# A change to a kernel

A Trainium2 kernel in raw Bass. Each change is traced through the code before it is run; then its result is given, and at the end why.

## The inputs

From the reference program:

~~~python
D_MODEL = 1024
BATCH = 1
SEQ = 1024
DEPTH = 1
N_META = 16
ATTN_WIDTH = D_MODEL // 2
SSM_WIDTH = D_MODEL - ATTN_WIDTH
N_ATTN_HEADS = 4
QK_DIM = ATTN_WIDTH // N_ATTN_HEADS // 2
V_DIM = 2 * QK_DIM
ROT_DIM = QK_DIM // 4
ROPE_THETA = 500000.0
SSM_GROUP = 16
N_SSM_GROUPS = SSM_WIDTH // SSM_GROUP
SSM_STATE = 64
D_FF = -(-8 * D_MODEL // (3 * 256)) * 256
Q_BLOCK = 128
EPS = 1e-6
QK_COLS = N_ATTN_HEADS * QK_DIM
V_COLS = N_ATTN_HEADS * V_DIM
IN_COLS = 4 * QK_COLS + V_COLS + SSM_WIDTH
_first_inputs = first_inputs
_narrow_inputs = first_inputs
D_PLE = 256
RET_HEAD_DIM = 128
RET_WIDTH = D_MODEL // 2
RET_HEADS = RET_WIDTH // RET_HEAD_DIM
RET_CHUNK = 128
RWKV_HEAD_DIM = 64
RWKV_WIDTH = D_MODEL - RET_WIDTH
RWKV_HEADS = RWKV_WIDTH // RWKV_HEAD_DIM
DECAY_LORA = 64
AAA_LORA = 64
GATE_LORA = 128
D_FF_2 = ((8 * D_MODEL + 3 * 256 - 1) // (3 * 256)) * 256
RET_COLS = 4 * RET_WIDTH
RWKV_COLS = 3 * RWKV_WIDTH + DECAY_LORA + AAA_LORA + GATE_LORA
def setup_inputs(seed=0):
    out = dict(first_inputs(seed))
    for name, value in second_inputs(seed + 1).items():
        if name != "x":
            out[name + "_2"] = value
    return out
def setup_inputs(seed=0):
    import zlib
    import numpy as np
    out = dict(_drawn_inputs(seed))
    spreads = {}
    factors = {}
    for name, (base, spread) in spreads.items():
        noise = np.random.default_rng([zlib.crc32(name.encode()), seed]).standard_normal(out[name].shape)
        drawn = base * np.exp(spread * noise) if base else spread * noise
        out[name] = __import__('jax').numpy.asarray(drawn.astype(out[name].dtype))
    for name, factor in factors.items():
        out[name] = (out[name] * factor).astype(out[name].dtype)
    return out
~~~

## The kernel

This version passes the check below. Parts that the changes do not touch are left out, as marked.

~~~python
import math
from contextlib import ExitStack
import numpy as np
import concourse.bass as bass
from concourse import mybir
F32, F32R, BF16 = mybir.dt.float32, mybir.dt.float32r, mybir.dt.bfloat16
ACT = mybir.ActivationFunctionType
ALU = mybir.AluOpType
X_AXIS = mybir.AxisListType.X
MUL, ADD, SUB = ALU.mult, ALU.add, ALU.subtract
P = 128
D = 1024
T = 1024
META = 16
L = META + T
KT = D // P
NT = T // P
BANK = 512
FF = 2816
FT = FF // P
EPS = 1e-6
HEADS, QK, VD = 4, 64, 128
ROT, THETA = QK // 4, 500000.0
LAM_INIT = 0.8 - 0.6 * math.exp(-0.3 * 0)
GROUPS, SG, SN = 32, 16, 64
OCT = 8
NOCT = L // OCT
BLOCKS, RUN = 10, NOCT // 10
PAIRS = GROUPS // 2
GB = 8
LAGS = OCT + 1
RH, RD = 4, 128
WH, WN = 8, 64
CH = 64
RW_TILES = 14
RW_ORDER = (12, 13) + tuple(range(12))
SLOTS = 6
U_SSM, U_V, U_QK, U_GLU, U_OUT = 0, 4, 8, 16, 18
# ... lines 39 to 48 left out
AT_W = AT_ACT + 2 * KT * L * 4
AT_CONST = AT_W + 2 * SLOTS * 4096
ARENA = AT_CONST + 7168
# ... lines 52 to 54 left out
    def post(self, ins, sem):
        ins.then_inc(sem, 1)
        self.given[sem.name] = self.given.get(sem.name, 0) + 1
        return self.given[sem.name]
    def give(self, ins, sem):
        self.eng.wait_ge(sem, self.post(ins, sem))
# ... lines 61 to 63 left out
def build(nc, t):
    place = lambda name, shape, dt, at: nc.alloc_sbuf_tensor_at(name, shape, dt, offset=at)
# ... lines 66 to 73 left out
    ones = place("ones", [P, P], F32, AT_CONST + 512)
# ... lines 75 to 79 left out
    eps_col = small[:, 255:256]
    ps = nc.alloc_psum_tensor("ps", [P, 8, BANK], F32)
# ... lines 82 to 86 left out
    AT_MIX = AT_KEEP + 4352
    AT_HEADS = ARENA + 33408
    AT_PROJ = AT_HEADS + 39168
    AT_OUT = AT_PROJ + 10496
    NEAR = META + BANK
# ... lines 92 to 100 left out
    w_hi_made, w_ready, unit_done = sem("w_hi_made"), sem("w_ready"), sem("unit_done")
    act_step, dve_step = sem("act_step"), sem("dve_step")
# ... lines 103 to 113 left out
    acts, ws = (act_hi, act_lo), (w_hi, w_lo)
# ... lines 115 to 123 left out
    FAR = [("u", m, s) for m in range(4) for s in (0, 2)] + [("u", m, 1) for m in range(4)] + [("v", i, 1) for i in range(HALF, NT)] + [("qk", m, 1) for m in range(8)]
    FAR_U = 12
    FAR_PIECES = sum(1 if s == 2 else 4 for _, _, s in FAR) + 1
# ... lines 127 to 136 left out
    def far_done(n):
        kind, m, _ = FAR[n]
# ... lines 139 to 143 left out
    TB, TG, TQ = 8, 4, 2
    u_in = place("u_in", [P, GROUPS, NOCT], F32, ARENA)
    xs = place("xs", [P, 2, PAIRS, NOCT + 1], F32, ARENA + 16640)
    tables_at = {}
    at = AT_HEADS
    for name, shape in (("ssm_vec", [P, 3, PAIRS]), ("wv", [P, 24, PAIRS]), ("b_t", [P, 2, PAIRS, SG]), ("c_t", [P, 2, PAIRS, SG]), ("c_n", [P, 2, PAIRS, SG]),
                        ("bb", [P, 2, PAIRS, SG]), ("pw", [P, 2, PAIRS, LAGS]), ("d_t", [P, PAIRS, SG]), ("ca", [P, 2, 2, TQ, LAGS, SG]),
                        ("cab", [P, 2, TQ * LAGS * SG]), ("g_t", [P, 2, 2, TQ, OCT, SG]), ("g_tmp", [P, 2, TQ * OCT * SG]), ("gt_out", [P, 2, TQ, 2, P]),
                        ("kd", [SG, TG, 2 * P])):
        tables_at[name] = place(f"{name}_s", shape, F32, at)
# ... lines 154 to 166 stand in the diff
    m_t = place("m_t", [P, TG, P], F32, AT_OUT + 4384)
    factors_ready = sem("factors_ready")
    ssm_landed = sem("ssm_landed")
    ca_ready, tables_stored, g_ready, g_turned, gt_ready = sem("ca_ready"), sem("tables_stored"), sem("g_ready"), sem("g_turned"), sem("gt_ready")
    kd_psum, kd_ready, ssm_s, ssm_x, ssm_scanned = (
        sem("kd_psum"), sem("kd_ready"), sem("ssm_s"), sem("ssm_x"), sem("ssm_scanned"))
    tab_landed = sem("tab_landed")
    y_psum, y_kept, y_landed = sem("y_psum"), sem("y_kept"), sem("y_landed")
    def attention_tiles(h, at):
        pairs, keys, tiles = 2 - h, META + BANK * (h + 1), HALF * (h + 1) + 1
        tiles_at = {}
        for name, shape, dt in (("q_pair", [P, pairs, 2, BANK], F32), ("k_pair", [P, pairs, 2, keys], F32), ("v_pair", [P, pairs, tiles, 2 * VD], F32),
                                ("e_br", [P, 2, 2, keys], F32), ("a_t", [P, tiles, P], F32), ("o_n", [P, 2, VD], F32), ("o_sq", [P, VD], BF16)):
# ... lines 180 to 187 left out
    o_normed, o_turned, o_hi, o_lo = sem("o_normed"), sem("o_turned"), sem("o_hi"), sem("o_lo")
    qk_landed, v_landed = sem("qk_landed"), sem("v_landed")
    HEAD_UNITS = HEADS * HALF
    ATT_STEPS = 1 + 4 * (HEAD_UNITS + 1)
# ... lines 192 to 201 left out
    def score_rows(h, u, br):
        n = (unit_of(h, u)[1] + 1) * P + META
# ... lines 204 to 215 stand in the diff
        sem("y_hi"), sem("y_lo"), sem("glu_psum"), sem("glu_sig"), sem("glu_sq"), sem("glu_sum"), sem("glu_root"),
        sem("glu_prod"), sem("glu_hi"), sem("glu_lo"))
# ... lines 218 to 333 left out
        sem(f"rw_{name}") for name in ("mm", "dve", "act", "pool", "norm", "turn", "rooted")]
    prep_mm, prep_dve, prep_act, prep_pool, prep_landed, gg_landed = (
        sem("prep_mm"), sem("prep_dve"), sem("prep_act"), sem("prep_pool"), sem("prep_landed"), sem("gg_landed"))
    rw_landed, pool_step, mix_hi, mix_lo = sem("rw_landed"), sem("pool_step"), sem("mix_hi"), sem("mix_lo")
# ... lines 338 to 369 left out
                [ff_unit(f, kind, m)] if part == 0 else [] for kind, m, part in FF_CHUNKS]
# ... lines 371 to 378 stand in the diff
                    + token_starts(range(U_PLE, U_PLE + 10)) + [[]] * NORM_STEPS)
    def spread(total, n):
        return [total * (k + 1) // n - total * k // n for k in range(n)]
    def fills(norm, proj, rest):
# ... lines 383 to 411 stand in the diff
                EVENTS[phase].append(("dense", len(ORDER)))
            done += n
        assert done == len(dense) and len(mix) == len(FILLS[phase])
    ORDER += [(1, u) for chunk in dense_starts for u in chunk]
    AT = {key: pos for pos, key in enumerate(ORDER)}
# ... lines 417 to 419 left out
    def _(sp):
        for pos, (_, u) in enumerate(ORDER):
            if pos >= SLOTS:
                sp.wait_ge(unit_done, pos - SLOTS + 1)
            sp.dma_start(w_raw[:, pos % SLOTS], t["weights"][u]).then_inc(w_landed[pos % SLOTS], 16)
    @block.gpsimd
    def _(pool):
        made = [0]
        def split_to(n):
            for pos in range(made[0], min(n, len(ORDER))):
                s = pos % SLOTS
                raw = w_raw[:, s]
                pool.wait_ge(w_landed[s], 16 * (pos // SLOTS + 1))
                pool.tensor_tensor(w_hi[:, s], raw, ones[:, 0:1].to_broadcast([P, 1024]), MUL).then_inc(w_hi_made, 1)
                pool.wait_ge(w_hi_made, pos + 1)
                pool.tensor_tensor(w_lo[:, s], raw, w_hi[:, s].bitcast(F32), SUB).then_inc(w_ready, 1)
                made[0] = pos + 1
        pool_given = {}
        def give(ins, sem, value=None):
            ins.then_inc(sem, 1)
            pool_given[sem.name] = pool_given.get(sem.name, 0) + 1
            assert value in (None, pool_given[sem.name])
            pool.wait_ge(sem, pool_given[sem.name])
        def mul(out, a, b, sem=pool_step, value=None, op=MUL):
            give(pool.tensor_tensor(out, a, b, op), sem, value)
# ... lines 445 to 489 left out
        def input_factors(b):
# ... lines 491 to 497 left out
            mul(second, back(1), inp(1))
            mul(g_t[:, b % 2, 0], first, second, op=SUB)
# ... lines 500 to 511 stand in the diff
            for side, started in EVENTS[phase]:
                split_to(started + 4)
# ... lines 514 to 517 left out
    def _(act):
        tally = Tally(act)
        give, post, take = tally.give, tally.post, tally.take
        loads = [0, 0, 0]
        stores = [0, 0, 0]
        def fn(out, in_, func, **kw):
            return act.activation(out, in_, func, **kw)
# ... lines 525 to 528 left out
        def load_row(c, n, into=row):
            g, rows, r0, _ = tiles_of(c)[n]
# ... lines 531 to 540 left out
        def spills_landed(*slots):
            for r in slots:
                act.wait_ge(spilled[r], 16 * spills[r])
# ... lines 544 to 601 left out
        def project_far():
            act.wait_ge(rope_done, ROPES)
            act.dma_start(rope[:, :, 0:BANK], t["rope"][:, :, NEAR:L]).then_inc(const_landed, 16)
            for n, (kind, m, s) in enumerate(FAR):
                if kind == "qk" and m >= 2:
                    store_far(m - 2)
                if s != 2:
# ... lines 609 to 614 stand in the diff
                    c0, c1 = SPANS[s]
                    o0, o1 = {0: (META // OCT, NEAR // OCT), 1: (0, BANK // OCT), 2: (0, META // OCT)}[s]
                    src = ps[:, n % 2, 0:c1 - c0].rearrange("p (c s) -> p c s", s=OCT)
                    give(fn(u_t[:, m % 2, :, o0:o1].rearrange("p s c -> p c s"), src, ACT.Copy), proj_kept)
                    if s:
                        first, last = (0, NEAR // OCT) if s == 2 else (NEAR // OCT, NOCT)
                        spill(t["u_scratch"][m][:, :, first:last], u_t[:, m % 2, :, 0:last - first], m % 2)
                elif kind == "v":
                    spills_landed(0)
                    act.wait_ge(*far_done(n))
# ... lines 625 to 634 stand in the diff
                    give(fn(qk_raw[:, m % 2, 0:BANK], ps[:, 0, :], ACT.Copy, scale=QK ** -0.5 if m < 4 else 1.0), proj_kept)
# ... lines 636 to 642 left out
        def load_ssm():
            for dst, name in ((ssm_vec[:, :, :], "ssm_vec"), (b_t[:, :, :, :], "ssm_b"), (c_t[:, :, :, :], "ssm_c"),
                              (glu_vec, "glu_vec")):
# ... lines 646 to 651 stand in the diff
            act.dma_start(ca2[:, :, :, :, :], t["ca_scratch"][b]).then_inc(tab_landed, 16)
            for s in range(OCT):
                act.dma_start(m_t[SG * s:SG * s + SG], t["kd_scratch"][:, TG * b:TG * b + TG, SG * (OCT - s):SG * (OCT - s) + P]).then_inc(tab_landed, 16)
        def ssm():
# ... lines 656 to 659 left out
            for b in range(TB):
# ... lines 661 to 671 left out
                act.dma_start(t["gt_scratch"][b], gt_out[:, b % 2]).then_inc(tables_stored, 16)
# ... lines 673 to 678 stand in the diff
                take(ssm_s)
                for ri in range(2):
                    give(fn(xs[:, ri, q, 1:NOCT + 1], ps[:, 2 + ri, 0:TQ * NOCT].rearrange("p (q c) -> p q c", q=TQ), ACT.Copy), ssm_x if ri else act_step)
# ... lines 682 to 688 stand in the diff
                spills_landed(1)
# ... lines 690 to 707 left out
        def exponent(h, u, br):
# ... lines 709 to 714 left out
            give(fn(attn[h]["e_br"][:, v % 2, br, 0:n], score_rows(h, u, br), ACT.Exp,
                    bias=small[:, col:col + 1], accum_out=small[:, col + 2:col + 3]), s_exp)
        def attention(h):
            if h == 0:
# ... lines 719 to 721 left out
                act.wait_ge(tables_stored, 16 * 3 * TB)
# ... lines 723 to 733 left out
            for u in range(HEAD_UNITS + 1):
                v, more = HEAD_UNITS * h + u, u < HEAD_UNITS
                for step in range(4):
# ... lines 737 to 754 left out
                    if h and u == 2 * HALF and step == 2:
# ... lines 756 to 761 stand in the diff
            c0 = (META + BANK * h) // OCT
            for m in range(4):
                for j in range(8):
                    act.dma_start(y_raw[SG * j:SG * j + SG, m], y_view[:, :, 8 * m + j, c0:c0 + BANK // OCT]).then_inc(y_landed, 16)
            yield
            act.wait_ge(y_landed, 16 * 32 * (h + 1))
            whole = lambda a, m: a[:, m].rearrange("p t c -> p (t c)")
            for m in range(4):
                give(fn(whole(y_raw, m), whole(y_raw, m), ACT.Gelu), act_step)
            for m in range(4):
                give(fn(yh[:, m], whole(y_raw, m), ACT.Copy), y_hi)
            yield
            for m in range(4):
                if m % 2:
# ... lines 776 to 786 stand in the diff
                act.wait_ge(glu_prod, 4 * (2 * h + 1) + m + 1)
                give(fn(act_hi[:, 4 + m, cols].rearrange("p (c t) -> p t c", t=OCT), y_raw[:, m], ACT.Copy), glu_hi)
            yield
        def mix_product(h):
            total = (acc_dense, acc_mix)[h]
            for j in range(2):
                for uu in range(4):
                    for k in range(HALF):
# ... lines 795 to 801 left out
                        if uu == 3:
                            if k < HALF - 1:
                                act.wait_ge(mix_psum, (HALF - 1) * (2 * h + j) + k + 1)
                            else:
                                act.wait_ge(unit_done, AT[h, U_OUT + 4 * j + 3] + 1)
# ... lines 807 to 1161 left out
        def last_product(h):
# ... lines 1163 to 1167 left out
            for j in range(2):
                for uu in range(5):
                    for k in range(HALF):
                        if uu == 3:
                            if k < HALF - 1:
                                act.wait_ge(gate_psum, (HALF - 1) * (2 * h + j) + k + 1)
                            else:
                                act.wait_ge(unit_done, AT[h, U_PLE + 5 * j + 3] + 1)
# ... lines 1176 to 1179 left out
        def dense_half(h):
            yield from out_product(h)
            yield from dense_norm(3, h)
            yield from feed_forward(1, h)
            yield from dense_norm(4, h)
# ... lines 1185 to 1191 stand in the diff
            yield from mix_product(h)
            yield from mix_norm(h)
# ... lines 1194 to 1197 left out
        act.wait_ge(ssm_landed, 16 * 6)
# ... lines 1199 to 1201 left out
        projection, states = project(), ssm()
        for side in PROJ_EVENTS:
# ... lines 1204 to 1214 stand in the diff
                next(mix if side == "mix" else dense)
            for gen in (mix, dense):
                for _ in gen:
                    pass
        for _ in dense_half(1):
# ... lines 1220 to 1223 left out
    def _(pe):
        tally = Tally(pe)
        post, take = tally.post, tally.take
# ... lines 1227 to 1254 left out
        def project_far():
            pe.wait_ge(proj_kept, len(PROJ))
            pe.wait_ge(rope_done, ROPES)
            for n, (kind, m, s) in enumerate(FAR):
                free = len(PROJ) + n - (kind != "qk")
                if n:
                    pe.wait_ge(proj_kept, free)
                for part in range(1 if s == 2 else 4):
                    if kind == "u":
                        far_inputs(n, m, s, part)
                    elif kind == "v":
                        far_values(n, m, part)
                    else:
                        dense_products(AT[1, U_QK + m], ps[:, 0, :], part, half_cols(1), 3)
                        if m and part == 1:
                            rotate_far(m - 1)
                    yield
            rotate_far(7)
            yield
# ... lines 1274 to 1308 left out
        def value_product(n, i):
# ... lines 1310 to 1312 left out
            for k in range(KT):
# ... lines 1314 to 1317 left out
                if i == NT and k % 2:
                    mm.then_inc(unit_done, 1)
# ... lines 1320 to 1327 left out
        def ssm():
            yield
            for b in range(TB):
# ... lines 1331 to 1345 left out
                for n in range(TQ):
                    for ri in range(2):
                        mm = pe.transpose(ps[:, 6 + b % 2, P * (2 * n + ri):P * (2 * n + ri) + P], g_t[:, b % 2, ri, n].rearrange("p s h -> p (s h)"), ident[:, :])
# ... lines 1349 to 1356 stand in the diff
                for ri in range(2):
# ... lines 1358 to 1362 left out
                yield
# ... lines 1364 to 1370 stand in the diff
                    pe.wait_ge(y_kept, 2 * b)
# ... lines 1372 to 1420 left out
        def attention(h):
            yield
            if h == 0:
                pe.wait_ge(kd_ready, TB)
                pe.wait_ge(gt_ready, TB)
            pe.wait_ge(qk_landed, 16 * 4 * (2 if h == 0 else 3))
            for u in range(HEAD_UNITS + 1):
                v, more = HEAD_UNITS * h + u, u < HEAD_UNITS
                for step in range(4):
                    if more and not late(h, u) and step < 2 - narrow(h, u):
                        scores(h, u, step)
                        if narrow(h, u):
                            scores(h, u, 1)
                    if u and step == 0:
                        turn_weights(h, u - 1, 0)
                    if u and step == 1:
                        for b in range(1, len(key_batches(unit_of(h, u - 1)[1])) + 1):
                            turn_weights(h, u - 1, b)
                    if u and step == 2:
                        if u == 1:
                            pe.wait_ge(v_landed, 16 * 2 * (2 if h == 0 else 3))
                        if h and u == 2 * HALF + 1:
                            pe.wait_ge(v_landed, 16 * 2 * 4)
                        weigh_values(h, u - 1)
                    if u and step == 3:
                        pe.wait_ge(o_normed, v)
                        post(pe.transpose(ps[:, 7, VD:2 * VD], attn[h]["o_n"][:, (v - 1) % 2], ident[:, :]), o_turned)
                    if late(h, u) and step >= 2:
                        if h and u == 2 * HALF and step == 2:
                            pe.wait_ge(qk_landed, 16 * 4 * 4)
                        if step == 2:
                            pe.wait_ge(at_ready, TURNS[v])
# ... lines 1453 to 1474 stand in the diff
        def mix_product(h):
            if h:
                pe.wait_ge(down_added, 2 * HALF * (FT // 2))
            else:
                pe.wait_ge(y_kept, 2 * TB)
                pe.wait_ge(proj_kept, len(PROJ) + len(FAR))
                pe.wait_ge(rope_done, ROPES + 8)
            for j in range(2):
                for uu in range(4):
                    if j == 0:
                        pe.wait_ge(*((o_lo, HEAD_UNITS * (h + 1)) if uu < 2 else (glu_lo, 4 * (h + 1))))
                    for k in range(HALF):
                        if j and uu == 0:
                            pe.wait_ge(mix_kept, 2 * HALF * h + k + 1)
                        token_product(AT[h, U_OUT + 4 * j + uu], k, uu, acts, tok_cols(HALF * h + k), (0, 3, 0), mix_psum)
                        yield
        def mix_norm(h):
            pe.wait_ge(mix_kept, 2 * HALF * (h + 1))
            yield from turn_rows(1, h)
        def turn_rows(c, h):
            gx, gt_ = rows_before(c, h), turns_before(c, h)
            for step in range(NORM_STEPS):
# ... lines 1497 to 1503 left out
                    post(mm, dense_turned)
# ... lines 1505 to 1511 stand in the diff
            yield from mix_product(h)
            yield from mix_norm(h)
            yield from feed_forward(0, h)
        def dense_products(pos, out, part, x, last):
            s = pos % SLOTS
            if part == 0:
                pe.wait_ge(w_ready, pos + 1)
# ... lines 1519 to 1521 left out
            if part == last:
                mm.then_inc(unit_done, 1)
# ... lines 1524 to 1535 left out
        def down(f, h, q, n):
            e = 2 * f + h
            k, j, done = n // 2, n % 2, 2 * HALF * (FT // 2 * e + q) + n
            if n == 0:
                pe.wait_ge(w_ready, AT[h, ff_unit(f, "down", 2 * q + 1)] + 1)
                pe.wait_ge(ff_lo, FT * e + 2 * q + 2)
            if done >= 2:
                pe.wait_ge(down_added, done - 1)
# ... lines 1544 to 1896 left out
        projection, states = project(), ssm()
        for side in PROJ_EVENTS:
# ... lines 1899 to 1909 stand in the diff
                next(mix if side == "mix" else dense)
# ... lines 1911 to 1913 left out
        for _ in dense_half(1):
            pass
    @block.vector
    def _(dve):
        tally = Tally(dve)
        give, post, take = tally.give, tally.post, tally.take
        def tt(out, a, b, op, signal=dve_step):
            give(dve.tensor_tensor(out, a, b, op), signal)
        def ts(out, a, s0, op0, s1=None, op1=None, signal=dve_step):
            give(dve.tensor_scalar(out, a, s0, s1, op0) if op1 is None else dve.tensor_scalar(out, a, s0, s1, op0, op1), signal)
        def stt(out, a, s, b, op0, op1, signal=dve_step):
            give(dve.scalar_tensor_tensor(out=out, in0=a, scalar=s, in1=b, op0=op0, op1=op1), signal)
        def inverse(out, a, signal=dve_step):
            give(dve.reciprocal(out, a), signal)
        def first_norm():
            tiles = tiles_of(0)
            dve.wait_ge(gain_landed, 16)
            for step in range(len(tiles) + 2):
                if 1 <= step <= len(tiles):
                    g, rows, _, _ = tiles[step - 1]
# ... lines 1934 to 1966 left out
        def project_far():
            for kind, m, s in FAR:
                if s != 2:
                    yield
                    yield
                if kind == "qk" and m:
                    rope_far(m - 1)
                if s != 2:
                    yield
                yield
            rope_far(7)
            yield
# ... lines 1979 to 2021 left out
        def attention(h):
            yield
            for u in range(HEAD_UNITS + 1):
                v, more = HEAD_UNITS * h + u, u < HEAD_UNITS
                for step in range(4):
                    if step == 0 and u and late(h, u - 1):
                        difference(h, u - 1)
                    if more and not late(h, u) and step < 2 - narrow(h, u):
                        row_maximum(h, u, step)
                        if narrow(h, u):
                            row_maximum(h, u, 1)
                    if step == 0 and u >= 2:
                        output_low(h, u - 2)
                    if u and step == 0:
                        keep_turned(h, u - 1, 0)
                    if u and step == 1:
                        for b in range(1, len(key_batches(unit_of(h, u - 1)[1])) + 1):
                            keep_turned(h, u - 1, b)
                    if more and step == 2 and not late(h, u):
                        difference(h, u)
                    if u and step == 3:
                        take(o_root)
                        r = small[:, 160 + (v - 1) % 2:161 + (v - 1) % 2]
                        stt(attn[h]["o_n"][:, (v - 1) % 2], ps[:, 7, 0:VD], r, sub_gain[:, :], MUL, MUL, o_normed)
                    if late(h, u) and step >= 2:
                        row_maximum(h, u, step - 2)
                    if u == HEAD_UNITS and step == 3:
                        output_low(h, u - 1)
                    yield
# ... lines 2051 to 2064 left out
        def discretise():
# ... lines 2066 to 2108 left out
            for n in (1, 2, 4):
                tmp = cab[:, :, 0:PAIRS * n].rearrange("p a (q h) -> p a q h", h=n)
# ... lines 2111 to 2116 left out
        def both_ways(table, power, signal):
            for ri in range(2):
                give(dve.tensor_copy(table[:, 0, ri], power[:, 0]), dve_step)
            ts(table[:, 1, 0], power[:, 1], -1.0, MUL)
            give(dve.tensor_copy(table[:, 1, 1], power[:, 1]), signal)
        def build_factors(b):
# ... lines 2123 to 2128 left out
            one, two = [cab[:, n].rearrange("p (q l h) -> p q l h", q=TQ, l=LAGS) for n in range(2)]
# ... lines 2130 to 2134 left out
            tt(ca[:, b % 2, 1], one, two, ADD, ca_ready)
        def run_powers():
# ... lines 2137 to 2172 stand in the diff
                tt(two, end(1 - ri), power(1), MUL)
                tt(one, one, two, ADD if ri else SUB)
                tt(out, out, one, ADD, signal if ri else dve_step)
        def ssm():
            discretise()
            build_factors(0)
            build_factors(1)
            yield
# ... lines 2181 to 2184 left out
            for b in range(TB):
                yield
# ... lines 2187 to 2205 stand in the diff
                take(y_hi)
                tt(yl[:, m], whole(y_raw, m), yh[:, m].bitcast(F32), SUB, y_lo)
            yield
            for m in range(4):
# ... lines 2210 to 2215 stand in the diff
            for m in range(4):
                y = whole(y_raw, m)
                stt(y, y, glu_vec[:, 4 + m:5 + m], rinv[:, :], MUL, MUL, glu_prod)
            cols = slice(META + BANK * h, META + BANK * h + BANK)
            for m in range(4):
                take(glu_hi)
                turned = lambda a: a[:, 4 + m, cols].rearrange("p (c t) -> p t c", t=OCT)
                tt(turned(act_lo), y_raw[:, m], turned(act_hi).bitcast(F32), SUB, glu_lo)
            yield
# ... lines 2225 to 2244 left out
        def low_dense(h, k):
            take(dense_hi)
            for b in range(2):
                where = (slice(None), slice(4 * b, 4 * b + 4), tok_cols(HALF * h + k))
# ... lines 2249 to 2255 stand in the diff
            for n in range(8 * HALF):
                yield
            yield from mix_norm(h)
            yield from feed_forward(0, h)
        def residual_half(h):
# ... lines 2261 to 2263 left out
            for step in range(NORM_STEPS):
# ... lines 2265 to 2275 left out
                if step >= 2:
                    g, _, _, c0 = tiles[step - 2]
# ... lines 2278 to 2582 left out
        def last_product(h):
            take(p_hi_made)
            tt(p_parts[1][:, :, :], p_raw[:, :, :], p_parts[0][:, :, :].bitcast(F32), SUB, p_ready)
            for j in range(2):
                for uu in range(5):
                    for k in range(HALF):
                        if uu == 4:
# ... lines 2590 to 2592 left out
                            else:
                                dve.wait_ge(unit_done, AT[h, U_PLE + 5 * j + 4] + 1)
# ... lines 2595 to 2609 left out
        projection, states = project(), ssm()
        for side in PROJ_EVENTS:
# ... lines 2612 to 2622 stand in the diff
                next(mix if side == "mix" else dense)
# ... lines 2624 to 2626 left out
        for _ in dense_half(1):
            pass
    ctx.close()
def declare(nc, arrays):
    t = {k: nc.dram_tensor(k, a.shape, mybir.dt.from_np(a.dtype), kind="ExternalInput").ap() for k, a in arrays.items()}
    scratch = {"res": (T, D), "u_scratch": (4, P, OCT, NOCT), "qk_scratch": (8, P, L), "v_scratch": (NT + 1, P, HEADS * VD), "ca_scratch": (8, P, 2, 2, LAGS, SG), "gt_scratch": (8, P, 2, 2, P), "kd_scratch": (SG, GROUPS, 2 * P), "y_scratch": (P, GROUPS, NOCT),
               "rw": (24, P, T), "g_scratch": (NT, P, RH * RD)}
    for k, shape in scratch.items():
# ... lines 2635 to 2665 left out
    pos = np.arange(T, dtype=f)
# ... lines 2667 to 2763 left out
~~~

## The check

Each version is built for the chip and then run in the instruction-level simulator with its race detector on. The run must end, and the outputs must be finite and agree with the reference within bounds. A version can fail by a data race, a semaphore race, a deadlock, NaN or inf, wrong values, a read of memory that it has not written, or a refusal by the build. The simulator fills memory that was never written with NaN and refuses most reads of bytes that still belong to an earlier tile.

## Change 1, to the kernel above

~~~diff
--- before.py
+++ after.py
@@ -154,13 +154,12 @@
         at += 4 * math.prod(shape[1:])
     assert at <= AT_PROJ
     ssm_vec, wv, b_t, c_t, c_n, bb, pw, d_t, ca, cab, g_t, g_tmp, gt_out, kd = tables_at.values()
-    wx = place("wx", [P, 4, PAIRS], F32, AT_CONST + 6400)
     a_step = place("a_step", [P, 2, 2, PAIRS], F32, AT_CONST + 6144)
-    SCAN_PARTS = 11
+    SCAN_PARTS = 13
+    VECTOR_PAIRS = 10
     a_run = place("a_run", [P, 2, 2, PAIRS], F32, AT_OUT)
     px = place("px", [P, 2, PAIRS, RUN], F32, AT_OUT + 256)
-    local = place("local", [P, 2, 2, PAIRS, BLOCKS], F32, AT_OUT + 1920)
-    spread_tmp = place("spread_tmp", [P, 2, 4, BLOCKS - 1, RUN - 1], F32, AT_OUT + 1920)
+    scan_tmp = [place("scan_tmp_vector", [P, 2, 324], F32, AT_OUT + 1920), place("scan_tmp_pool", [P, 2, 216], F32, AT_OUT + 4512)]
     gt = place("gt", [P, 2, TQ, 2, P], F32, AT_OUT)
     yb = place("yb", [P, TG, NOCT], F32, AT_OUT)
     ca2 = place("ca2", [P, 2, TQ, LAGS, SG], F32, AT_OUT + 2080)
@@ -204,12 +203,15 @@
         first = 4 + br if narrow(h, u) else 4
         banks = (n + BANK - 1) // BANK
         return ps[:, first:first + banks, :].rearrange("p b n -> p (b n)")[:, 0:n]
-    y_raw = place("y_raw", [P, 4, OCT, BANK // OCT], F32, AT_MIX)
-    yh = place("yh", [P, 4, BANK], F32R, AT_MIX + 8192)
-    yl = place("yl", [P, 4, BANK], F32R, AT_MIX + 16384)
-    ysq = place("ysq", [P, 4, BANK], F32, AT_MIX + 24576)
-    sig = place("sig", [P, 4, BANK], F32, AT_MIX + 32768)
-    rinv = place("rinv", [P, BANK], F32, AT_MIX + 40960)
+    def glu_tiles(h):
+        at = (ARENA, AT_MIX)[h]
+        tiles_at = [place(f"y_raw_{h}", [P, 4, OCT, BANK // OCT], F32, at)]
+        for n, (name, dt) in enumerate((("yh", F32R), ("yl", F32R), ("ysq", F32), ("sig", F32))):
+            tiles_at.append(place(f"{name}_{h}", [P, 4, BANK], dt, at + 8192 * (n + 1 if h or n < 2 else 2 * n - 3)))
+        tiles_at.append(place(f"rinv_{h}", [P, BANK], F32, at + (40960 if h else 16384)))
+        return tiles_at
+    glu_at = [glu_tiles(0), glu_tiles(1)]
+    glu_bank = lambda h, m: 4 + m if h else 2 + m % 2
     glu_vec = small[:, 192:200]
     GLU_STEPS = 4
     y_hi, y_lo, glu_psum, glu_sig, glu_sq, glu_sum, glu_root, glu_prod, glu_hi, glu_lo = (
@@ -371,8 +373,7 @@
     def token_starts(us):
         return [[u] if i == 0 else [] for u in us for i in range(HALF)]
     NORM_STEPS, RET_STEPS, RW_STEPS = HALF + 2, 4 * HALF + 1, 14 * NT + 4
-    glu_starts = lambda h: [[], [(h, U_GLU), (h, U_GLU + 1)]] + [[]] * (GLU_STEPS - 2)
-    heads_starts = glu_starts(0) + [[]] * ATT_STEPS + glu_starts(1)
+    heads_starts = [[]] * (ATT_STEPS + 1) + [[U_GLU, U_GLU + 1]] + [[]] * (GLU_STEPS - 2)
     mix_starts = [[]] * NORM_STEPS + [[U_RW + m] for m in RW_ORDER] + [[u] for u in range(U_RET, U_RET + 16)] + [[]] * (RET_STEPS + RW_STEPS)
     first_starts = token_starts(range(U_OUT, U_OUT + 8)) + [[]] * NORM_STEPS + ff_starts(0)
     dense_starts = (token_starts(range(U_WO, U_WO + 8)) + [[]] * NORM_STEPS + ff_starts(1) + [[]] * NORM_STEPS
@@ -383,29 +384,30 @@
         ahead = norm + proj + [0] * 16 + [2] * RET_STEPS + [8, 5]
         return ahead + spread(rest - sum(ahead), RW_STEPS - 2)
     def fills_heads(ahead, through, rest):
-        return [ahead, 0, 0, 0] + [ahead] + spread(through - 2 * ahead, ATT_STEPS - 1) + [8, 4, 4, rest - through - 16]
+        return [ahead] + spread(through - ahead, ATT_STEPS - 1) + [8, 4, 4, rest - through - 16]
     FILLS = {1: fills_heads(8, 8 * HALF + NORM_STEPS + 224, len(first_starts)),
              2: fills([10, 8, 6, 6, 4, 4], [0] * RW_TILES, len(first_starts)),
              3: fills([5, 3, 3, 3, 8, 10], [1] * NORM_STEPS + [0] * (RW_TILES - NORM_STEPS), len(dense_starts))}
     PROJ_EVENTS = ["proj", "ssm"] + ["proj"] * 5 + ["ssm", "proj"] * TB + ["proj"] * 5
     assert PROJ_EVENTS.count("proj") == len(PROJ) + 2
     def head_events():
-        events, done = ["heads"] + ["far"] * 8, 8
-        extra = [[]] * 18 + [["ssm"]] * (TB + SCAN_PARTS + 2) + ([[]] * 3 + [["ssm"]]) * (TB - 1)
-        early = 14
+        events, done, early = ["heads"] + ["far"] * 8, 8, 14
+        states, scan, outputs = 13, 21, 38
+        at = [states + b for b in range(TB)] + [scan + n for n in range(SCAN_PARTS)] + [outputs - 1] + [outputs + 3 * b for b in range(TB)]
+        gated = (60, 63, 65, 67)
         for n in range(ATT_STEPS - 1):
             now = 8 + 2 * (n + 1) if n < early else min(FAR_PIECES, 8 + 2 * early + (FAR_PIECES - 8 - 2 * early) * (n + 1 - early) // (ATT_STEPS - 5 - early))
-            events += ["heads"] + ["far"] * (now - done) + (extra[n] if n < len(extra) else [])
+            events += ["heads"] + ["far"] * (now - done) + ["ssm"] * at.count(n) + ["glu"] * gated.count(n)
             done = now
-        assert done == FAR_PIECES and len(extra) <= ATT_STEPS - 1
+        assert done == FAR_PIECES and events.count("ssm") == TB + SCAN_PARTS + 1 + TB
         return events
     HEAD_EVENTS = head_events()
-    ORDER = [(0, u) for u in range(U_V, U_GLU)] + [(0, u) for u in range(U_V)] + [(1, u) for u in range(U_V, U_GLU)]
+    ORDER = [(0, u) for u in range(U_V, U_GLU)] + [(0, u) for u in range(U_V)] + [(1, u) for u in range(U_V, U_GLU)] + [(0, U_GLU), (0, U_GLU + 1)]
     EVENTS, PHASE_START = {}, {}
     for phase, h, mix, dense in ((1, 1, heads_starts, first_starts), (2, 0, mix_starts, first_starts), (3, 1, mix_starts, dense_starts)):
         EVENTS[phase], PHASE_START[phase], done = [], len(ORDER), 0
         for step, n in zip(mix, FILLS[phase]):
-            ORDER += [u if isinstance(u, tuple) else (h, u) for u in step]
+            ORDER += [(h, u) for u in step]
             EVENTS[phase].append(("mix", len(ORDER)))
             for chunk in dense[done:done + n]:
                 ORDER += [(1 - h, u) for u in chunk]
@@ -500,12 +502,54 @@
             mul(first, back(0), inp(1))
             mul(second, back(1), inp(0))
             mul(g_t[:, b % 2, 1], first, second, g_ready, b + 1, ADD)
+        own = slice(VECTOR_PAIRS, PAIRS)
+        owned = PAIRS - VECTOR_PAIRS
+        own_tmp = lambda n: [scan_tmp[1][:, a, 0:n] for a in range(2)]
+        def scan_within(steps):
+            x = xs[:, :, own, 1:NOCT + 1].rearrange("p r q (i j) -> p r q i j", j=RUN)
+            now, other = [a.rearrange("p (r q i) -> p r q i", r=2, q=owned) for a in own_tmp(2 * owned * BLOCKS)]
+            factor = lambda a: a_step[:, a, :, own].unsqueeze(3).to_broadcast([P, 2, owned, BLOCKS])
+            for j in steps:
+                mul(now, x[:, :, :, :, j - 1], factor(0))
+                mul(other, x[:, ::-1, :, :, j - 1], factor(1))
+                mul(now, now, other, op=ADD)
+                mul(x[:, :, :, :, j], x[:, :, :, :, j], now, op=ADD)
+        def scan_ends():
+            now, other = [a.rearrange("p (r q) -> p r q", r=2) for a in own_tmp(2 * owned)]
+            for i in range(1, BLOCKS):
+                before, end = RUN * i, RUN * i + RUN
+                mul(now, xs[:, :, own, before], a_run[:, 0, :, own])
+                mul(other, xs[:, ::-1, own, before], a_run[:, 1, :, own])
+                mul(now, now, other, op=ADD)
+                mul(xs[:, :, own, end], xs[:, :, own, end], now, op=ADD)
+        def scan_spread(q, last):
+            x = xs[:, :, q:q + 2, 1:NOCT + 1].rearrange("p r q (i j) -> p r q i j", j=RUN)
+            shape = [P, 2, BLOCKS - 1, RUN - 1]
+            end = lambda ri: x[:, ri, :, 0:BLOCKS - 1, RUN - 1].unsqueeze(3).to_broadcast(shape)
+            power = lambda ri: px[:, ri, q:q + 2, 0:RUN - 1].unsqueeze(2).to_broadcast(shape)
+            one, two = [a.rearrange("p (q i j) -> p q i j", q=2, i=BLOCKS - 1) for a in own_tmp(math.prod(shape[1:]))]
+            for ri in range(2):
+                out = x[:, ri, :, 1:BLOCKS, 0:RUN - 1]
+                mul(one, end(ri), power(0))
+                mul(two, end(1 - ri), power(1))
+                mul(one, one, two, op=ADD if ri else SUB)
+                give(pool.tensor_tensor(out, out, one, ADD), ssm_scanned if last and ri else pool_step)
         pool.wait_ge(const_landed, 16 * 5)
         split_to(6)
         pool.wait_ge(factors_ready, 1)
         for b in range(TB):
             input_factors(b)
             split_to(8 + b)
+        split_to(20)
+        pool.wait_ge(ssm_x, TB)
+        pool.wait_ge(factors_ready, 2)
+        for part in range(3):
+            scan_within(range(1 + 4 * part, 5 + 4 * part))
+            split_to(21 + part)
+        scan_ends()
+        for n in range(owned // 2):
+            scan_spread(VECTOR_PAIRS + 2 * n, n == owned // 2 - 1)
+            split_to(25 + n)
         split_to(PHASE_START[2] + 4)
         for phase, h in ((2, 0), (3, 1)):
             mix = mixing(h)
@@ -609,6 +653,8 @@
                     for part in range(3):
                         yield
                 if kind == "u":
+                    if s == 1 and m:
+                        load_inputs(m - 1)
                     if s != 2:
                         spills_landed(m % 2)
                     act.wait_ge(*far_done(n))
@@ -625,10 +671,7 @@
                     give(fn(v_o[:, :], ps[:, n % 2, :], ACT.Copy), proj_kept)
                     spill(t["v_scratch"][m], v_o[:, :], 0)
                     if n == FAR_U:
-                        spills_landed(0, 1)
-                        for e in range(OCT):
-                            act.dma_start(u_in[SG * e:SG * e + SG], t["u_scratch"][:, :, e, :].rearrange("m (g h) c -> h (m g) c", h=SG)).then_inc(ssm_landed, 16)
-                        load_input_factors(0)
+                        load_inputs(3)
                 else:
                     act.wait_ge(qk_stored[m % 2], 16 * (4 + m // 2))
                     act.wait_ge(*far_done(n))
@@ -646,6 +689,11 @@
                 act.dma_start(dst, t[name]).then_inc(ssm_landed, 16)
             for par in range(2):
                 act.dma_start(d_t[SN * par:SN * par + SG], t["ssm_d"][:, par:GROUPS:2]).then_inc(ssm_landed, 16)
+        def load_inputs(m):
+            spills_landed(m % 2)
+            act.wait_ge(ssm_landed, 16 * (6 + OCT * m))
+            for e in range(OCT):
+                act.dma_start(u_in[SG * e:SG * e + SG, 8 * m:8 * m + 8], t["u_scratch"][m, :, e, :].rearrange("(g h) c -> h g c", h=SG)).then_inc(ssm_landed, 16)
         def load_input_factors(b):
             act.dma_start(gt[:, b % 2], t["gt_scratch"][b]).then_inc(tab_landed, 16)
         def load_tables(b):
@@ -673,6 +721,9 @@
                 yield
             for b in range(TB):
                 q = slice(TQ * b, TQ * b + TQ)
+                if b == 0:
+                    spills_landed(0, 1)
+                    load_input_factors(0)
                 if b + 1 < TB:
                     act.wait_ge(tab_landed, 16 * (b + 1))
                     load_input_factors(b + 1)
@@ -682,7 +733,7 @@
                 yield
             for part in range(SCAN_PARTS):
                 yield
-            act.wait_ge(ssm_scanned, 1)
+            act.wait_ge(ssm_scanned, 2)
             load_tables(0)
             yield
             for b in range(TB):
@@ -756,6 +807,7 @@
                         load_values(1, 1)
                     yield
         def glu(h):
+            y_raw, yh, yl, ysq, sig, rinv = glu_at[h]
             if h == 0:
                 spills_landed(0, 1)
             y_view = t["y_scratch"].rearrange("(t h) g c -> h t g c", h=SG)
@@ -776,11 +828,11 @@
                     act.wait_ge(unit_done, AT[h, U_GLU + m // 2] + 1)
                 else:
                     take(glu_psum)
-                give(fn(sig[:, m], ps[:, 4 + m, :], ACT.Sigmoid, bias=glu_vec[:, m:m + 1]), glu_sig)
+                give(fn(sig[:, m], ps[:, glu_bank(h, m), :], ACT.Sigmoid, bias=glu_vec[:, m:m + 1]), glu_sig)
             act.preload_act_table_set("natural_log_exp_and_others")
             yield
             take(glu_sum)
-            give(fn(rinv[:, :], ps[:, 4, :], ACT.Ln, bias=eps_col, scale=1.0 / (4 * P)), act_step)
+            give(fn(rinv[:, :], ps[:, glu_bank(h, 0), :], ACT.Ln, bias=eps_col, scale=1.0 / (4 * P)), act_step)
             give(fn(rinv[:, :], rinv[:, :], ACT.Exp, scale=-0.5), glu_root)
             cols = slice(META + BANK * h, META + BANK * h + BANK)
             for m in range(4):
@@ -1185,7 +1237,6 @@
             yield from last_product(h)
             yield from dense_norm(5, h)
         def heads_half(h):
-            yield from glu(0)
             yield from attention(h)
             yield from glu(h)
         def first_dense(h):
@@ -1204,11 +1255,12 @@
             next(projection if side == "proj" else states)
         for _ in projection:
             pass
-        heads = attention(0)
-        far = project_far()
+        heads, far, gated = attention(0), project_far(), glu(0)
         for side in HEAD_EVENTS:
-            next({"heads": heads, "ssm": states, "far": far}[side])
+            next({"heads": heads, "ssm": states, "far": far, "glu": gated}[side])
         for _ in far:
+            pass
+        for _ in gated:
             pass
         for phase, mix, dense in ((1, heads_half(1), first_dense(0)), (2, mixing(0), first_dense(1)), (3, mixing(1), dense_half(0))):
             for side, _ in EVENTS[phase]:
@@ -1349,8 +1401,7 @@
                 post(mm, g_turned)
                 yield
             for b in range(TB):
-                if b == 0:
-                    pe.wait_ge(ssm_landed, 16 * (6 + OCT))
+                pe.wait_ge(ssm_landed, 16 * (6 + OCT * (b // 2 + 1)))
                 pe.wait_ge(tab_landed, 16 * (b + 1))
                 if b:
                     pe.wait_ge(ssm_x, b)
@@ -1364,7 +1415,7 @@
             for part in range(SCAN_PARTS):
                 yield
             yield
-            pe.wait_ge(ssm_scanned, 1)
+            pe.wait_ge(ssm_scanned, 2)
             for b in range(TB):
                 pe.wait_ge(tab_landed, 16 * (TB + 9 * (b + 1)))
                 if b:
@@ -1453,22 +1504,26 @@
                         scores(h, u, step - 2)
                     yield
         def glu(h):
+            y_raw, yh, yl, ysq, sig, rinv = glu_at[h]
             yield
             pe.wait_ge(y_lo, 4 * (h + 1))
-            pe.wait_ge(o_lo, HEAD_UNITS * (h + 1))
+            if h:
+                pe.wait_ge(o_lo, HEAD_UNITS * 2)
             for m in range(4):
                 pos = AT[h, U_GLU + m // 2]
                 pe.wait_ge(w_ready, pos + 1)
+                if h == 0 and m >= 2:
+                    pe.wait_ge(glu_sig, m - 1)
                 for k in range(4):
                     w0 = BANK * (m % 2) + P * k
                     for w, a in PASSES:
-                        mm = pe.matmul(ps[:, 4 + m, :], ws[w][:, pos % SLOTS, w0:w0 + P], (yh, yl)[a][:, k, :],
+                        mm = pe.matmul(ps[:, glu_bank(h, m), :], ws[w][:, pos % SLOTS, w0:w0 + P], (yh, yl)[a][:, k, :],
                                        start=(k, w, a) == (0, 0, 0), stop=(k, w, a) == (3, 1, 0))
                 post(mm, unit_done if m % 2 else glu_psum)
             yield
             for m in range(4):
                 pe.wait_ge(glu_sq, 4 * h + m + 1)
-                mm = pe.matmul(ps[:, 4, :], ones[:, :], ysq[:, m, :], start=m == 0, stop=m == 3)
+                mm = pe.matmul(ps[:, glu_bank(h, 0), :], ones[:, :], ysq[:, m, :], start=m == 0, stop=m == 3)
             post(mm, glu_sum)
             yield
             yield
@@ -1505,7 +1560,6 @@
                 yield
             pe.wait_ge(dense_ready, gt_ + HALF)
         def heads_half(h):
-            yield from glu(0)
             yield from attention(h)
             yield from glu(h)
         def first_dense(h):
@@ -1899,11 +1953,12 @@
             next(projection if side == "proj" else states)
         for _ in projection:
             pass
-        heads = attention(0)
-        far = project_far()
+        heads, far, gated = attention(0), project_far(), glu(0)
         for side in HEAD_EVENTS:
-            next({"heads": heads, "ssm": states, "far": far}[side])
+            next({"heads": heads, "ssm": states, "far": far, "glu": gated}[side])
         for _ in far:
+            pass
+        for _ in gated:
             pass
         for phase, mix, dense in ((1, heads_half(1), first_dense(0)), (2, mixing(0), first_dense(1)), (3, mixing(1), dense_half(0))):
             for side, _ in EVENTS[phase]:
@@ -2137,36 +2192,37 @@
             give(dve.tensor_copy(px[:, 0, :, 0], a_step[:, 0, 0]), dve_step)
             give(dve.tensor_copy(px[:, 1, :, 0], a_step[:, 1, 1]), dve_step)
             wide = lambda v, n: v.unsqueeze(2).to_broadcast([P, PAIRS, n])
-            scratch = local[:, :].rearrange("p a r q i -> p a (r q i)")
             for have, n in ((1, 1), (2, 2), (4, 4), (8, RUN - 8)):
-                tmp = scratch[:, :, 0:PAIRS * n].rearrange("p a (q h) -> p a q h", h=n)
+                tmp = scan_tmp[0][:, :, 0:PAIRS * n].rearrange("p a (q h) -> p a q h", h=n)
                 cmul(px[:, 0, :, have:have + n], px[:, 1, :, have:have + n], wide(px[:, 0, :, have - 1], n), wide(px[:, 1, :, have - 1], n),
                      px[:, 0, :, 0:n], px[:, 1, :, 0:n], tmp[:, 0], tmp[:, 1])
-            both_ways(a_run, px[:, :, :, RUN - 1], dve_step)
+            both_ways(a_run, px[:, :, :, RUN - 1], factors_ready)
         def scan_within(steps):
-            x = xs[:, :, :, 1:NOCT + 1].rearrange("p r q (i j) -> p r q i j", j=RUN)
-            now, other = local[:, 0], local[:, 1]
-            factor = lambda n: a_step[:, n].unsqueeze(3).to_broadcast([P, 2, PAIRS, BLOCKS])
+            n = VECTOR_PAIRS
+            x = xs[:, :, 0:n, 1:NOCT + 1].rearrange("p r q (i j) -> p r q i j", j=RUN)
+            now, other = [scan_tmp[0][:, a, 0:2 * n * BLOCKS].rearrange("p (r q i) -> p r q i", r=2, q=n) for a in range(2)]
+            factor = lambda a: a_step[:, a, :, 0:n].unsqueeze(3).to_broadcast([P, 2, n, BLOCKS])
             for j in steps:
                 tt(now, x[:, :, :, :, j - 1], factor(0), MUL)
                 tt(other, x[:, ::-1, :, :, j - 1], factor(1), MUL)
                 tt(now, now, other, ADD)
                 tt(x[:, :, :, :, j], x[:, :, :, :, j], now, ADD)
         def scan_ends(blocks):
-            now, other = wx[:, 0:2, :], wx[:, 2:4, :]
+            n = VECTOR_PAIRS
+            now, other = [scan_tmp[0][:, a, 0:2 * n].rearrange("p (r q) -> p r q", r=2) for a in range(2)]
             for i in blocks:
                 before, end = RUN * i, RUN * i + RUN
-                tt(now, xs[:, :, :, before], a_run[:, 0], MUL)
-                tt(other, xs[:, ::-1, :, before], a_run[:, 1], MUL)
+                tt(now, xs[:, :, 0:n, before], a_run[:, 0, :, 0:n], MUL)
+                tt(other, xs[:, ::-1, 0:n, before], a_run[:, 1, :, 0:n], MUL)
                 tt(now, now, other, ADD)
-                tt(xs[:, :, :, end], xs[:, :, :, end], now, ADD)
-        def scan_spread(part, signal):
-            q = slice(4 * part, 4 * part + 4)
+                tt(xs[:, :, 0:n, end], xs[:, :, 0:n, end], now, ADD)
+        def scan_spread(q0, q1, signal):
+            q, shape = slice(q0, q1), [P, q1 - q0, BLOCKS - 1, RUN - 1]
             x = xs[:, :, q, 1:NOCT + 1].rearrange("p r q (i j) -> p r q i j", j=RUN)
-            shape = [P, 4, BLOCKS - 1, RUN - 1]
             end = lambda ri: x[:, ri, :, 0:BLOCKS - 1, RUN - 1].unsqueeze(3).to_broadcast(shape)
             power = lambda ri: px[:, ri, q, 0:RUN - 1].unsqueeze(2).to_broadcast(shape)
-            one, two = spread_tmp[:, 0], spread_tmp[:, 1]
+            size = math.prod(shape[1:])
+            one, two = [scan_tmp[0][:, a, 0:size].rearrange("p (q i j) -> p q i j", q=q1 - q0, i=BLOCKS - 1) for a in range(2)]
             for ri in range(2):
                 out = x[:, ri, :, 1:BLOCKS, 0:RUN - 1]
                 tt(one, end(ri), power(0), MUL)
@@ -2187,19 +2243,20 @@
             dve.wait_ge(ssm_x, TB)
             run_powers()
             yield
-            for part in range(4):
-                scan_within(range(1 + 3 * part, 4 + 3 * part))
+            for part in range(6):
+                scan_within(range(1 + 2 * part, 3 + 2 * part))
                 yield
             for blocks in (range(1, 6), range(6, BLOCKS)):
                 scan_ends(blocks)
                 yield
-            for part in range(4):
-                scan_spread(part, ssm_scanned if part == 3 else dve_step)
+            for q0, q1 in ((0, 3), (3, 6), (6, 8), (8, VECTOR_PAIRS)):
+                scan_spread(q0, q1, ssm_scanned if q1 == VECTOR_PAIRS else dve_step)
                 yield
             yield
             for b in range(TB):
                 yield
         def glu(h):
+            y_raw, yh, yl, ysq, sig, rinv = glu_at[h]
             yield
             whole = lambda a, m: a[:, m].rearrange("p t c -> p (t c)")
             for m in range(4):
@@ -2210,6 +2267,8 @@
                 take(glu_sig)
                 y = whole(y_raw, m)
                 tt(y, y, sig[:, m], MUL, glu_prod)
+                if h == 0:
+                    dve.wait_ge(unit_done, AT[0, U_GLU + 1] + 1)
                 tt(ysq[:, m], y, y, MUL, glu_sq)
             yield
             take(glu_root)
@@ -2249,7 +2308,6 @@
                 tt(act_lo[where], ps[:, 2 * (k % 2) + b, :].rearrange("p (k n) -> p k n", k=4), act_hi[where].bitcast(F32), SUB,
                    dense_ready if b else dve_step)
         def heads_half(h):
-            yield from glu(0)
             yield from attention(h)
             yield from glu(h)
         def first_dense(h):
@@ -2612,11 +2670,12 @@
             next(projection if side == "proj" else states)
         for _ in projection:
             pass
-        heads = attention(0)
-        far = project_far()
+        heads, far, gated = attention(0), project_far(), glu(0)
         for side in HEAD_EVENTS:
-            next({"heads": heads, "ssm": states, "far": far}[side])
+            next({"heads": heads, "ssm": states, "far": far, "glu": gated}[side])
         for _ in far:
+            pass
+        for _ in gated:
             pass
         for phase, mix, dense in ((1, heads_half(1), first_dense(0)), (2, mixing(0), first_dense(1)), (3, mixing(1), dense_half(0))):
             for side, _ in EVENTS[phase]:
~~~

### Trace

1. Hunks in order.
 - Tiles: `wx`, `local` and `spread_tmp` go; `scan_tmp` has a Vector tile (2592 B at AT_OUT+1920) and a Pool tile (1728 B at AT_OUT+4512). `SCAN_PARTS` is 13 and `VECTOR_PAIRS` is 10.
 - `glu_tiles(h)`: half 0 moves to ARENA, with banks 2 and 3 through `glu_bank`.
 - Schedule: `heads_starts`, `fills_heads`, `head_events`, and `ORDER` gains two GLU units.
 - Pool: scan of pairs 10..15, `factors_ready` 2, `ssm_x` TB, last increment on `ssm_scanned`.
 - ACT: `load_inputs(m)`, `load_input_factors(0)` moved, wait `ssm_scanned` 2, new banks, generator `gated`.
 - PE: waits on `ssm_landed` per b, `ssm_scanned` 2, `glu_sig` m-1.
 - DVE: scan of pairs 0..9, `factors_ready` on `a_run`, `unit_done` before `ysq`.

2. Scratch sizes. NOCT is 130 and RUN is 13. The Vector spread of 3 pairs needs 3·9·12 = 324 floats, exactly the tile. `scan_within` needs 2·10·10 = 200, and the powers need 16·8 = 128. Pool's spread needs 2·9·12 = 216, exactly its tile. The tiles end at 1920+2592 = 4512 and at 6240. `m_t` starts at 4384 and overlaps both, but `load_tables(0)` follows `act.wait_ge(ssm_scanned, 2)`. `gt` at AT_OUT (4096 B) overlaps `a_run` and `px`; `run_powers` follows `dve.wait_ge(ssm_x, TB)`, so the last state product has been read by then. Pool starts after `factors_ready` 2. The space is ordered.

3. Does Pool read whole powers? `both_ways(a_run, ..., factors_ready)` signals on its last copy, and each earlier DVE operation was given and waited for. Pool uses SBUF only. The pair ranges 0..9 and 10..15 are disjoint, as are the scratch tiles.

4. Input loads. `load_ssm` gives six increments of 16. `load_inputs(m)` waits 16·(6+8m) before issuing eight more, so b = 0 waits for 224, b = 3 for 352 and b = 7 for 608. Each value needs every earlier DMA complete, so mixed batches cannot satisfy it. `load_input_factors(0)` raises `tab_landed` to 16 before PE's first wait.

5. Trip counts. ATT_STEPS is 69. The ssm events number 8+13+1+8 = 30: n = 13..20, 21..33, 37, then 38..59 by threes. The DVE scan yields 1+6+2+4 = 13. The glu events are 60, 63, 65 and 67, four for four yields.

6. Can Pool's scan starve the weights? `ORDER` has 12+4+12 = 28 units before GLU. `split_to(20)` needs position 19, hence `unit_done` 14, reached by piece 28 (n = 9). `ssm_x` 8 comes at n = 20 with 42 pieces done; qk begins at piece 52, near n = 30. `split_to(26)` needs `unit_done` 20, met once the v pieces end at piece 52, before the wait around n = 37. The last spread precedes `split_to(27)`. No cycle appears there.

7. `ssm_scanned`. DVE's last spread runs `tt(out, out, one, ADD, signal if ri else dve_step)`. That goes through `give`, which is `self.eng.wait_ge(sem, self.post(ins, sem))`: increment, then wait for 1. Pool's last operation is `give(pool.tensor_tensor(out, out, one, ADD), ssm_scanned if last and ri else pool_step)`. Its own `pool_given` also starts at zero, so it too waits for 1.
 - Are the two increments ordered? Pool depends on DVE only through `factors_ready` 2, before both scans. DVE's spread waits for nothing from Pool's spread.
 - So the count goes 0, 1, 2 in either order. If Pool is first, DVE's wait for 1 is met by Pool's increment while DVE's own add is in flight; the reverse holds for Pool. Each wait for 1 can be met by either increment. The PE and ACT waits for 2 need both and are sound, but the two self-waits are not. This is a semaphore race in the structure on every schedule, near n = 33.

8. GLU half 0 memory. `y_raw` is at 0, `yh` and `ysq` at 8192, `yl` and `rinv` at 16384, `sig` at 24576..32768, all below 33408. The y loads follow `spills_landed(0, 1)` after the last output at n = 59, so `u_in` and `xs` have been read. `ysq` over `yh` is held by `dve.wait_ge(unit_done, AT[0, U_GLU + 1] + 1)`, which is 30. `rinv` over `yl` follows `glu_sum`.

9. GLU banks: m = 0, 2 use bank 2 and m = 1, 3 use bank 3. PE waits `glu_sig` 1 before m = 2 and 2 before m = 3, which closes the first reuse. Then the sum matmul writes `glu_bank(0, 0)`, bank 2, after `glu_sq` 1. DVE posts that after `glu_sig` 1 and `unit_done` 30. Does either imply that ACT's sigmoid m = 2 has left bank 2? That sigmoid posts `glu_sig` 3, while PE's m = 3 needed only 2. Nothing printed orders the read before the start=True write. The PSUM page of the Trainium skill makes concurrent PE and ScalarE access to one bank and quadrant a collision. This is a second fault: an unordered bank access at about n = 65.

10. Does PE at n = 63, waiting for a sigmoid that ACT issues at n = 65, deadlock? ACT must pass heads steps n = 64 and 65 first. The lines of ACT's attention there are left out. The visible PE partners for its exponents and for unit 14's turned output are issued by n = 63, so no cycle is shown.

11. Ranking. The doubled `ssm_scanned` increment with two waits for 1 is met first, in the scan, on any schedule. The bank 2 race comes later, in the gate. No build refusal or cycle was found. The forecast is a semaphore race, with a data race as the alternative if those self-waits are tolerated.

Verdict before the run: it fails with a semaphore race (chance of passing: 7 in 100).

### Result

The version failed with a semaphore race.

~~~text
SemaphoreRace: Pool (I-1442) increments semaphore 148:ssm_scanned from 1 to 2 and is not ordered after DVE (I-26001)'s wait for it >= 1, which can be met by DVE (I-25999) (incremented it to 1) and also by this update: on hardware the wait may pass after either.
~~~

## Trying a fix

Step 7 found it: Pool I-1442 raises `ssm_scanned` to 2 while DVE I-26001 waits for 1, met by I-25999 or Pool. Each engine needs its own count: Pool's existing `g_ready` reaches TB + 1. Step 9's bank 2 reuse and the following mix product need read waits too.

~~~diff
--- before.py
+++ after.py
@@ -534,5 +534,5 @@
                 mul(two, end(1 - ri), power(1))
                 mul(one, one, two, op=ADD if ri else SUB)
-                give(pool.tensor_tensor(out, out, one, ADD), ssm_scanned if last and ri else pool_step)
+                give(pool.tensor_tensor(out, out, one, ADD), g_ready if last and ri else pool_step)
         pool.wait_ge(const_landed, 16 * 5)
         split_to(6)
@@ -734,5 +734,6 @@
             for part in range(SCAN_PARTS):
                 yield
-            act.wait_ge(ssm_scanned, 2)
+            act.wait_ge(ssm_scanned, 1)
+            act.wait_ge(g_ready, TB + 1)
             load_tables(0)
             yield
@@ -1416,5 +1417,6 @@
                 yield
             yield
-            pe.wait_ge(ssm_scanned, 2)
+            pe.wait_ge(ssm_scanned, 1)
+            pe.wait_ge(g_ready, TB + 1)
             for b in range(TB):
                 pe.wait_ge(tab_landed, 16 * (TB + 9 * (b + 1)))
@@ -1523,4 +1525,6 @@
             yield
             for m in range(4):
+                if h == 0 and m == 0:
+                    pe.wait_ge(glu_sig, 3)
                 pe.wait_ge(glu_sq, 4 * h + m + 1)
                 mm = pe.matmul(ps[:, glu_bank(h, 0), :], ones[:, :], ysq[:, m, :], start=m == 0, stop=m == 3)
@@ -1535,4 +1539,5 @@
                 pe.wait_ge(proj_kept, len(PROJ) + len(FAR))
                 pe.wait_ge(rope_done, ROPES + 8)
+                pe.wait_ge(glu_root, 1)
             for j in range(2):
                 for uu in range(4):
~~~

DVE alone now raises `ssm_scanned`, and Pool alone takes `g_ready` from 8 to 9, after its own eight waits. ACT and PE wait for both. `glu_sig` 3 frees bank 2 before the sum, and `glu_root` 1 follows the Ln read before mix products, which likely use banks 2 and 3. The new waits name work PE has already enabled. Left-out users of ARENA or the banks remain the main risk, so passing is only somewhat likelier than not. Chance of passing: 62 in 100.

The patched version passed the check.

The run confirms the patch, which was not run on a chip. It cures the fault and keeps the split scan. "Each engine needs its own count" is too strong: by the rule, leaving out both self-waits and keeping the consumers' waits for 2 should also do. No run tested `glu_sig` 3 or `glu_root` 1 alone. The latter guesses at left-out bank lines and gives up any overlap of the first mix products with the gate's Ln and Exp.

## Why change 1 failed

The rule is that of a wait for at least a count: an increment that it did not count is safe when ordered after the wait, or after the increments that it counted. Pool's last add was ordered after neither for Vector's self-wait. Before the change only Vector raised the semaphore in the printed lines, so its tally was the whole count.

The gate's bank is a second, separate case, which no run reported. Before the change each sigmoid of half 0 had its own bank, and `glu_sq` 1 followed the read of the sum's bank.

On a chip the harm is probably nil (not run). In the printed lines neither engine reads the spread's result or reuses its scratch after its self-wait. The consumers wait for 2, and engine-attached increments fire on completion, as the PSUM page of the Trainium skill says.

The trace in hindsight. The forecast was right. Step 7 decided it and named the mechanism.

Step 2 is false in "the powers need 16·8 = 128": the largest `n` is `RUN - 8` = 5 (the 8 is `have`), so 16·5 = 80 floats.

Step 7 is too narrow in "Pool depends on DVE only through `factors_ready` 2". That is the only direct wait on DVE in Pool's printed scan lines, but Pool also waits for `ssm_x` from ACT, and its `split_to` calls between spreads wait on `w_landed`, whose loads wait for PE's `unit_done`. Those engines wait on DVE elsewhere, so an indirect path had to be ruled out too. The message still finds Pool's increment unordered after Vector's wait.

Step 6 rests partly on left-out far-projection lines, and step 10 on left-out attention lines.

Step 9's second fault is absent from the patched version, which adds `pe.wait_ge(glu_sig, 3)` before the sum. No run reported that fault. The result settles only the self-wait doubt.

To carry over. When work is split so that two engines increment one semaphore, check every helper that increments and then waits for its own engine's tally. Such a wait can be met by the other engine's increment, unless that increment is ordered after the wait or after the increments that the wait counts. A consumer's wait for the full total is sound.
